# A change to a kernel

A Trainium2 kernel in raw Bass. Each change is traced through the code before it is run; then its result is given, and at the end why.

## The inputs

From the reference program:

~~~python
D_MODEL = 1024
BATCH = 1
SEQ = 256
DEPTH = 1
CHUNK = 64
P_DIM = 256
SB_HEAD_DIM = 64
SB_WIDTH = 3 * D_MODEL // 8
SB_HEADS = SB_WIDTH // SB_HEAD_DIM
SB_QBLOCK = 128
ML_HEADS = 4
ML_WIDTH = 3 * D_MODEL // 8
ML_HEAD_DIM = ML_WIDTH // ML_HEADS
CONV_K = 4
SGU_WIDTH = D_MODEL - SB_WIDTH - ML_WIDTH
SGU_GROUPS = 4
SGU_GROUP_DIM = SGU_WIDTH // SGU_GROUPS
SGU_BLOCK = 128
IN_SPLITS = (SB_WIDTH, SB_WIDTH, SB_WIDTH, ML_WIDTH, ML_WIDTH, ML_WIDTH, ML_WIDTH, ML_HEADS, ML_HEADS, SGU_WIDTH, SGU_WIDTH)
N_IN = 3 * SB_WIDTH + 4 * ML_WIDTH + 2 * ML_HEADS + 2 * SGU_WIDTH
N_GROUPS = 4
EXPERTS_PER_GROUP = 8
N_EXPERTS = N_GROUPS * EXPERTS_PER_GROUP
TOP_K = 2
D_EXPERT = D_MODEL // 4
MOE_BLOCK = 512
EPS = 1e-6
F32 = jnp.float32
CONV_WIDTH = D_MODEL
CONV_TAPS = 31
DIFF_HEADS = 8
DIFF_HEAD_DIM = 64
DIFF_V_DIM = 2 * DIFF_HEAD_DIM
QK_WIDTH = DIFF_HEADS * 2 * DIFF_HEAD_DIM
ATTN_WIDTH = DIFF_HEADS * DIFF_V_DIM
ROPE_THETA = 500000.0
Q_BLOCK = 128
TOP_K_2 = 8
def setup_inputs(seed=0):
    out = dict(first_inputs(seed))
    for name, value in second_inputs(seed + 1).items():
        if name != "x":
            out[name + "_2"] = value
    return out
def setup_inputs(seed=0):
    import zlib
    import numpy as np
    out = dict(_drawn_inputs(seed))
    spreads = {}
    factors = {'conv_b': 3.664,
     'igate_b': 46.644,
     'sgu_ln_b': 3.869,
     'router_gb': 3.415,
     'router_eb': 2.961,
     'ple_norm_g': 2.904,
     'norm1_g_2': 2.667,
     'conv_dw_b_2': 4.176,
     'conv_ln_g_2': 3.118,
     'conv_ln_b_2': 7.364,
     'b_pw2_2': 5.397,
     'q_norm_g_2': 4.268,
     'k_norm_g_2': 5.502,
     'lambda_q1_2': 124.96,
     'lambda_k1_2': 124.312,
     'lambda_q2_2': 7.469,
     'lambda_k2_2': 4.346,
     'subln_g_2': 2.757}
    for name, (base, spread) in spreads.items():
        noise = np.random.default_rng([zlib.crc32(name.encode()), seed]).standard_normal(out[name].shape)
        drawn = base * np.exp(spread * noise) if base else spread * noise
        out[name] = __import__('jax').numpy.asarray(drawn.astype(out[name].dtype))
    for name, factor in factors.items():
        out[name] = (out[name] * factor).astype(out[name].dtype)
    return out
~~~

## The kernel

This version passes the check below. Parts that the changes do not touch are left out, as marked.

~~~python
import contextlib
import math
import numpy as np
import concourse.bass as bass
from concourse import mybir
F32 = mybir.dt.float32
I32 = mybir.dt.int32
BF16 = mybir.dt.bfloat16
F32R = mybir.dt.float32r
ALU = mybir.AluOpType
ACT = mybir.ActivationFunctionType
AX = mybir.AxisListType
P = 128
T = 256
TT = T // P
D = 1024
KC = D // P
EPS = 1e-6
RING = 6
SLOT = KC * 512
SBW, SBH, SBD = 384, 6, 64
MLW, MLH, MLD = 384, 4, 96
SGW, SGG, SGD = 256, 4, 64
CONV_K = 4
TAPS = 31
AH, AD = 8, 64
# ... lines 27 to 56 left out
    before = eng.value_load(m.lst[0:1, 2 * m.N - 1:2 * m.N], min_val=0, max_val=MAX_EXTRA * m.N)
# ... lines 58 to 61 left out
def moe_sp(sp, m, ev, start=True):
# ... lines 63 to 99 left out
def moe_act(act, m, ev, ps):
# ... lines 101 to 106 left out
    def one(g, r):
# ... lines 108 to 114 left out
        act.activation(m.ys[:, 0:512], ps[:, BD, :], ACT.Copy, scale=m.sc[:, 1:2]).then_inc(ev(m.p + "ya"), 1)
# ... lines 116 to 154 left out
        dve.tensor_scalar(m.S, m.iota[:, T:2 * T], m.sc[:, 0:1], None, ALU.is_equal).then_inc(ev(m.p + "S"), 1)
# ... lines 156 to 245 left out
def route_lists_dve(dve, m, ev, ps):
# ... lines 247 to 255 left out
    dve.tensor_copy(m.count, b[:, 2 * E:3 * E])
    dve.drain()
    dve.tensor_scalar(m.pos, m.pos, -1.0, None, ALU.add)
    c = m.count.rearrange("p (n h) -> p n h", h=2)
# ... lines 260 to 286 left out
def build_program(nc, A, out):
    ctx = contextlib.ExitStack()
    with ctx:
        def sb(name, shape, dt=F32):
            return ctx.enter_context(nc.sbuf_tensor(name, shape, dt))
        sems = {}
        def ev(name):
            if name not in sems:
                sems[name] = nc.alloc_semaphore(name=name)
            return sems[name]
        def renew():
            old = [name for name in sems if not name.startswith("w_in")]
            nc.clear_and_free_semaphores([sems.pop(name) for name in old])
        BIG, FAR = 1e30, 3e38
        loose = dict(allow_small_or_imprecise_dtypes=True)
        ring = sb("ring", [P, RING, SLOT])
        x_tm = sb("x_tm", [P, TT, D])
        hn_tm = sb("hn_tm", [P, TT, D])
        hT = sb("hT", [P, KC, T])
        ident = sb("ident", [P, P])
        ntri = sb("ntri", [P, P])
        nones = sb("nones", [P, P])
        sel4 = sb("sel4", [MLH, MLH, P])
        selq = sb("selq", [P, P])
        rows = sb("rows", [N_ROWS, P])
        cols = sb("cols", [P, N_ROWS])
        rows96 = sb("rows96", [40, MLD])
        cols96 = sb("cols96", [MLD, 40])
        gate_w = sb("gate_w", [P, KC, 2 * MLH])
        gate_b = sb("gate_b", [MLH, 2])
        stat = sb("stat", [P, 64])
        eps_c = sb("eps_c", [P, 1])
        EPSC = eps_c[:, 0:1]
        parts = sb("parts", [P, TT, D], F32R)
        slot_tok = sb("slot_tok", [P, T], F32R)
        mod = nc.dram_tensor("mod", [1, 6 * D], F32, kind="Internal").ap()
# ... lines 323 to 328 stand in the diff
        tri = sb("tri", [P, P])
        lst = sb("lst", [1, 320], I32)
        ps = ctx.enter_context(nc.psum_tensor("ps", [P, 8, 512], F32))
        WORK = 16032
        work = sb("work", [P, WORK])
        def carver(at=0):
            at = [at]
            def take(name, shape):
                n = 1
                for d in shape[1:]:
                    n *= d
                v = work[0:shape[0], at[0]:at[0] + n]
                at[0] += n
                assert at[0] <= WORK, (name, at[0])
                if len(shape) == 3:
                    v = v.rearrange("p (a b) -> p a b", a=shape[1])
                if len(shape) == 4:
                    v = v.rearrange("p (a b c) -> p a b c", a=shape[1], b=shape[2])
                return v
            return take
        mb = carver()
        qaT = mb("qaT", [P, 3, T])
        kaT = mb("kaT", [P, 3, T])
        va = mb("va", [P, TT, SBW])
        convbuf = mb("convbuf", [P, 2 * MLH * (T + CONV_K - 1)])
        cT = convbuf[0:MLD].rearrange("p (j t) -> p j t", j=2 * MLH)
        qkT = mb("qkT", [MLD, 2 * MLH, T])
        vba = mb("vba", [P, TT, MLH, MLD + 1])
        ob = mb("ob", [P, TT, MLW])
        uv = mb("uv", [P, TT, 2, SGW])
# ... lines 359 to 361 left out
        scratch = mb("scratch", [P, TT, D])
# ... lines 363 to 371 left out
        def moe_buffers(prefix, E):
# ... lines 373 to 381 left out
            m.count = take("count", [P, E])
# ... lines 383 to 385 left out
            m.tok3 = take("tok3", [P, 3 * TT, D // 2]).bitcast(BF16)
# ... lines 387 to 393 left out
            m.ys = take("ys", [P, D])
# ... lines 395 to 398 left out
            m.view_d = lambda slot: slot_view(slot, 4, D)
# ... lines 400 to 404 left out
        bc1 = m1.take("bc1", [P, D])
# ... lines 406 to 414 left out
        pg = m1.take("pg", [P, TT, D])
# ... lines 416 to 419 left out
        def load_d(w):
            def load(eng, slot, h, e, sem):
                eng.dma_start(slot_view(slot, 4, D)[:, 2 * h:2 * h + 2, :],
# ... lines 423 to 431 left out
        v_tm = mc("v_tm", [P, TT, D])
        gc = mc("gc", [P, TT, D])
# ... lines 434 to 437 left out
        qg = mc("qg", [P, 2, AD])
        subg = mc("subg", [P, 2 * AD])
        lqk = mc("lqk", [P, 4, AD])
        st2 = mc("st2", [P, 128])
        rot = mc("rot", [P, 2, TT, 8])
        lnm = mc("lnm", [P, T])
        qk_sq = qT.rearrange("p a b -> p (a b)").rearrange("p (t d) -> p t d", t=TT)
        gc_c = gc.rearrange("p t d -> p (t d)").rearrange("p (c t) -> p c t", c=KC)
        aT = mc("aT", [P, 3 * P])
        q_tm, k_tm, o_tm = kT.rearrange("p a b -> p (a b)").rearrange("p (t d) -> p t d", t=TT), hn_tm, hn_tm
        ga = uT.rearrange("p a b -> p (a b)")[:, 0:TT * D].rearrange("p (t d) -> p t d", t=TT)
# ... lines 449 to 452 left out
        bcs = qT.rearrange("p a b -> p (a b)")[:, 0:D]
        posi = sb("posi", [P, TT], I32)
        roti = sb("roti", [P, TT * 8], I32)
        invf = sb("invf", [P, 8])
        m2 = moe_buffers("b_", 64)
        m2.incs = (16, 16, 32)
        bc2 = m2.take("bc2", [P, 3, D])
# ... lines 460 to 495 left out
            for par in range(2):
                for r, x in enumerate(m.slots[par]):
                    slot_total[x] += m.incs[r] * m.N // 2
                    slot_user[x] = (m.p + "acc", 1)
            n_loads += 3 * m.N
        L_IN = [add_load(colblock(w_in, c * 384, 384), KC, 384, "proj", n)
                for c, n in enumerate((5, 8, 10, 14, 18, 20, 22))]
        L_IN.append(add_load(colblock(w_in, 2696, 512), KC, 512, "proj", 24))
        L_ADA = [add_load(colblock(A["w_ada_2"][0], n * 512, 512), KC, 512, "ada_part", n + 1) for n in range(12)]
        L_OUT = [add_load(colblock(A["w_out"][0], n * 512, 512), KC, 512, "o_proj", 2 * n + 2) for n in range(2)]
        N_MIX = len(loads)
        add_moe(m1)
        L_PLE = [add_load(colblock(A["ple_gate_w"][0], n * 512, 512), KC, 512, "ple_g", 2 * n + 2) for n in range(2)]
        L_PROJ = add_load(A["ple_proj_w"][0].rearrange("(k p) n -> p k n", p=P), 2, D, "ple_p", 4)
        w_in2 = A["w_in_2"][0]
        def cols2(c, by, value):
            return add_load(colblock(w_in2, 512 * c, 512), KC, 512, by, value)
        L_A = [cols2(c, "u_proj", v) for c, v in ((0, 8), (2, 8), (1, 16), (3, 16))]
        L_QKV = [cols2(4 + c, "qkv", 2 * c + 2) for c in range(6)]
        L_G = [cols2(10 + c, "gates2", 2 * c + 2) for c in range(4)]
        L_PW = [add_load(colblock(A["w_pw2_2"][0], n * 512, 512), KC, 512, "pw", 2 * n + 2) for n in range(2)]
        L_O2 = [add_load(colblock(A["w_out_2"][0], n * 512, 512), KC, 512, "o2", 2 * n + 2) for n in range(2)]
        L_SGU = add_load(colblock(A["w_sh_gu_2"][0], 0, 512), KC, 512, "sh_gu", 4)
        L_SD = add_load(A["w_sh_down_2"][0].rearrange("(k p) n -> p k n", p=P), 2, D, "sh_d", 1)
        add_moe(m2)
        NUM = (7, 3)
        def load(sp, i):
            x = loads[i]
            if x["free"]:
# ... lines 525 to 539 stand in the diff
                kw = {} if gain is None else dict(scale=cols[:, gain + c:gain + c + 1])
                act.activation(hT[:, c, :], ps[:, 4 + c // 2, (c % 2) * T:(c % 2 + 1) * T], ACT.Copy, **kw)
            act.drain().then_inc(ev(done), 1)
        def scale_rows(dve, name, gain=None, out=hn_tm):
            dve.wait_ge(ev(name), 1)
            for t in range(TT):
                if gain is None:
                    dve.tensor_scalar(out[:, t, :], x_tm[:, t, :], stat[:, 4 + t:5 + t], None, ALU.mult)
                else:
                    dve.scalar_tensor_tensor(out[:, t, :], x_tm[:, t, :], stat[:, 4 + t:5 + t], gain, ALU.mult,
                                             ALU.mult)
        def arrived(pe, i):
            pe.wait_ge(ev(f"w_in{loads[i]['slot']}"), loads[i]["here"])
        def transposes(pe, src, bank0, name):
            for c in range(KC):
                for t in range(TT):
                    last = pe.transpose(ps[:, bank0 + c // 2, (c % 2) * T + t * P:(c % 2) * T + (t + 1) * P],
                                        src[:, t, c * P:(c + 1) * P], ident[:])
                if c % 2:
                    last.then_inc(ev(name), 1)
        with nc.Block() as first:
            @first.sync
            def _(sp):
                xv = A["x"][0].rearrange("(t p) d -> p t d", p=P)
                for t in range(TT):
                    sp.dma_start(x_tm[:, t, :], xv[:, t, :]).then_inc(ev("x_in"), 16)
                def rowdma(dst, src):
                    sp.dma_start(dst, src).then_inc(ev("rows_in"), 16)
                rowdma(rows[R_N1:R_N1 + 8, :], A["norm1_g"][0].rearrange("(c p) -> c p", p=P))
# ... lines 569 to 574 left out
                rowdma(rows96[0:32, :], A["conv_w"][0].rearrange("k (j c) -> (k j) c", c=MLD))
                rowdma(rows96[32:40, :], A["conv_b"][0].rearrange("(j c) -> j c", c=MLD))
# ... lines 577 to 587 left out
                sp.dma_start(bc1, A["norm2_g"].to_broadcast([P, D])).then_inc(ev("n2_in"), 16)
# ... lines 589 to 594 left out
                sp.dma_start(bc1, A["final_g"].rearrange("(a d) -> a d", a=1).to_broadcast([P, D])).then_inc(ev("fg_in"), 16)
# ... lines 596 to 600 left out
            @first.gpsimd
            def _(pool):
                pool.memset(ident[:], 0.0)
                pool.memset(ntri[:], -1.0)
                pool.memset(nones[:], -1.0)
                pool.memset(sel4[:], 0.0)
                pool.memset(selq[:], 0.0)
                pool.memset(eps_c[:], EPS)
                pool.drain()
                pool.affine_select(out=ident[:], in_=ident[:], compare_op=ALU.not_equal, fill=1.0, base=0,
                                   pattern=[[-1, P]], channel_multiplier=1)
                pool.affine_select(out=ntri[:], in_=ntri[:], compare_op=ALU.is_ge, fill=0.0, base=0,
                                   pattern=[[-1, P]], channel_multiplier=1)
                pool.affine_select(out=sel4[:], in_=sel4[:], compare_op=ALU.not_equal, fill=1.0, base=0,
                                   pattern=[[-1, MLH], [0, P]], channel_multiplier=1)
                sq = selq[:].rearrange("p (a c) -> p a c", a=4)
                pool.affine_select(out=selq[:], in_=selq[:], compare_op=ALU.not_equal, fill=1.0, base=0,
                                   pattern=[[0, P]], channel_multiplier=1)
                for j in range(1, 4):
                    pool.drain()
                    pool.affine_select(out=selq[:], in_=selq[:], compare_op=ALU.not_equal, fill=1.0, base=-32 * j,
                                       pattern=[[0, P]], channel_multiplier=1)
                pool.memset(cT[:, :, 0:CONV_K - 1], 0.0)
                pool.memset(vba[:, :, :, MLD:MLD + 1], 1.0)
                pool.memset(ones[:], 1.0)
                pool.memset(zero[:], 0.0)
                pool.iota(iota[:, 0:T], pattern=[[1, T]], base=0, channel_multiplier=0, **loose)
                pool.iota(iota[:, T:], pattern=[[1, T]], base=-OFF, channel_multiplier=0, **loose)
                pool.iota(tok[:], pattern=[[P, TT]], base=-OFF, channel_multiplier=1, **loose)
# ... lines 630 to 636 stand in the diff
                                       pattern=[[0, 2], [1, P]], channel_multiplier=-1).then_inc(
                                           ev("sb_masked") if strict else ev("ml_masked"), 1)
                def mod_row(n):
                    pool.wait_ge(ev("ada_out"), n + 1)
                    pool.dma_start(mod[:, n * 512:(n + 1) * 512], modst[:]).then_inc(ev("mod_out"), 16)
                for h in range(SBH):
                    pool.wait_ge(ev("sb_softplus"), h + 1)
                    keep_causal(spb[:, h % 2, :], True)
                    mod_row(2 * h)
                    pool.wait_ge(ev("sb_weights"), h + 1)
# ... lines 647 to 666 stand in the diff
                act.drain().then_inc(ev("cols_ready"), 1)
                for c in range(KC):
                    act.wait_ge(ev("h_T"), c // 2 + 1)
                    act.activation(hT[:, c, :], ps[:, c // 2, (c % 2) * T:(c % 2 + 1) * T], ACT.Copy,
                                   scale=cols[:, R_N1 + c:R_N1 + c + 1])
                act.drain().then_inc(ev("hT_ready"), 1)
                act.activation(stat[:, 16:24], cols[:, R_C:R_C + 8], ACT.Exp, scale=-1.0).then_inc(ev("c_exp"), 1)
                g = 0
                def take(dst, view, func=ACT.Copy, **kw):
                    nonlocal g
                    act.wait_ge(ev("proj"), g + 1)
                    act.activation(dst, view(ps[:, g % 4, :]), func, **kw).then_inc(ev("proj_evac"), 1)
                    g += 1
                for j in range(2):
                    take(gT[:, j, :], lambda b: b[0:MLH, 0:T], ACT.Identity, bias=gate_b[:, j:j + 1])
                for c in range(3):
                    take(qaT[:, c, :], lambda b: b[:, 0:T], ACT.Copy, scale=SBD ** -0.5)
                for c in range(3):
                    take(kaT[:, c, :], lambda b: b[:, 0:T])
                for t in range(TT):
                    take(va[:, t, :], lambda b: b[:, 0:SBW])
                for j in range(2 * MLH):
                    take(cT[:, j, CONV_K - 1:], lambda b: b[0:MLD, 0:T])
                for t in range(TT):
                    take(vba[:, t, :, 0:MLD], lambda b: b[:, 0:MLW].rearrange("p (h d) -> p h d", h=MLH))
                for t in range(TT):
                    take(ob[:, t, :], lambda b: b[:, 0:MLW], ACT.Sigmoid)
                for t in range(TT):
                    take(uv[:, t, :, :].rearrange("p a c -> p (a c)"), lambda b: b[:, :], ACT.Gelu_apprx_tanh)
                act.drain().then_inc(ev("proj_all"), 1)
                def conv_silu():
# ... lines 698 to 700 left out
                    act.dma_start(lnb[:, 0, :], A["sgu_ln_g"].to_broadcast([P, SGW])).then_inc(ev("sgu_in"), 16)
                    act.dma_start(lnb[:, 1, :], A["sgu_ln_b"].to_broadcast([P, SGW])).then_inc(ev("sgu_in"), 16)
                def gate_ln():
                    act.activation(gT[:, 2, :], gT[:, 1, :], ACT.Abs)
                    act.drain()
                    act.activation(gT[:, 3, :], gT[:, 2, :], ACT.Exp, scale=-1.0)
                    act.drain()
                    act.activation(gT[:, 4, :], gT[:, 3, :], ACT.Ln, bias=1.0).then_inc(ev("f_ln"), 1)
                def ada(n):
                    act.wait_ge(ev("ada_part"), n + 1)
                    if n >= 1:
                        act.wait_ge(ev("ada_bc"), n)
                    act.copy(adap[:], ps[:, 2, :]).then_inc(ev("ada_row"), 1)
                for h in range(SBH):
                    zb = ps[:, 4 + h % 2, 0:3 * P]
                    act.wait_ge(ev("sb_z"), h + 1)
                    if h >= 2:
                        act.wait_ge(ev("sb_softplus"), h - 1)
                    act.activation(spt[:, h % 2, :], zb, ACT.Abs)
                    act.drain()
                    act.activation(spt[:, h % 2, :], spt[:, h % 2, :], ACT.Exp, scale=-1.0)
                    act.drain()
                    act.activation(spt[:, h % 2, :], spt[:, h % 2, :], ACT.Ln, bias=1.0).then_inc(ev("sb_ln"), 1)
                    ada(2 * h)
                    act.wait_ge(ev("sb_r"), h + 1)
                    if h >= 2:
                        act.wait_ge(ev("sb_y"), h - 1)
                    act.activation(amt[:, h % 2, :], zb, ACT.Exp).then_inc(ev("sb_weights"), 1)
                    ada(2 * h + 1)
                    if h == 1:
                        gate_ln()
                    if h == 2:
                        conv_silu()
                    if h == 4:
                        act.wait_ge(ev("g_scan"), 1)
                        act.activation(gT[:, 6, :], gT[:, 6, :], ACT.Exp).then_inc(ev("g_exp"), 1)
# ... lines 737 to 751 stand in the diff
                    bb = ps[:, 6, (h % 2) * T:(h % 2 + 1) * T]
# ... lines 753 to 761 stand in the diff
                                   scale=cols[:, R_YG + c:R_YG + c + 1])
                act.drain().then_inc(ev("yT_ready"), 1)
                norm(act, "h1_ready", "rstd2")
                chunks_out(act, "h2_T", "h2T_ready")
                part_out(act, m1, ev, 0)
                act.wait_ge(ev("g_shift"), 1)
                for t in range(TT):
                    act.activation(gr[:, t, :], gl[:, t, :], ACT.Exp, accum_out=stat[:, 16 + t:17 + t])
                act.drain().then_inc(ev("g_expd"), 1)
                part_out(act, m1, ev, 1)
                act.wait_ge(ev("e_shift"), 1)
                act.activation(er, er, ACT.Exp).then_inc(ev("e_expd"), 1)
                part_out(act, m1, ev, 2)
                moe_act(act, m1, ev, ps)
                norm(act, "h3_ready", "rstd3")
                chunks_out(act, "h3_T", "h3T_ready", R_PLE)
                act.wait_ge(ev("p_T"), 1)
                act.copy(pT.rearrange("p a b -> p (a b)"), ps[:, 0, :]).then_inc(ev("pT_ready"), 1)
                for n in range(2):
                    for t in range(TT):
                        act.wait_ge(ev("ple_g"), 2 * n + t + 1)
                        act.activation(pg[:, t, n * 512:(n + 1) * 512], ps[:, 4 + 2 * n + t, :], ACT.Sigmoid).then_inc(
                            ev("ple_sig"), 1)
                norm(act, "h4_ready", "rstd4")
            @first.vector
            def _(dve):
                dve.wait_ge(ev("rstd1"), 1)
                dve.memset(gT[:, 7, :], 1.0)
                for t in range(TT):
                    dve.tensor_scalar(hn_tm[:, t, :], x_tm[:, t, :], stat[:, 4 + t:5 + t], None,
                                      ALU.mult).then_inc(ev("hn1"), 1)
                dve.wait_ge(ev("c_exp"), 1)
                dve.tensor_scalar_add(stat[:, 16:24], stat[:, 16:24], 1.0)
                dve.drain()
                dve.reciprocal(stat[:, 16:24], stat[:, 16:24])
                dve.drain()
                dve.tensor_tensor(cact[:], cols[:, R_C:R_C + 8], stat[:, 16:24], ALU.mult)
# ... lines 799 to 849 left out
                mean = stat[:, 32:40].rearrange("p (t g) -> p t g", t=TT)
                var = stat[:, 24:32].rearrange("p (t g) -> p t g", t=TT)
                sq = hn_tm[:, 0, 0:TT * SGW].rearrange("p (t g c) -> p t g c", t=TT, g=SGG)
                full = [P, TT, SGG, SGD]
                dve.tensor_reduce(mean, v4, AX.X, ALU.add)
                dve.drain()
                dve.tensor_scalar(mean, mean, 1.0 / SGD, None, ALU.mult)
# ... lines 857 to 861 left out
                dve.tensor_reduce(var, sq, AX.X, ALU.add).then_inc(ev("sgu_var"), 1)
                dve.wait_ge(ev("sgu_rstd"), 1)
# ... lines 864 to 866 left out
                dve.tensor_tensor(v3, v3, lnb[:, 0:1, :].to_broadcast([P, TT, SGW]), ALU.mult)
                dve.drain()
                dve.tensor_tensor(v3, v3, lnb[:, 1:2, :].to_broadcast([P, TT, SGW]), ALU.add).then_inc(ev("sgu_v"), 1)
# ... lines 870 to 873 left out
                for h in range(MLH):
# ... lines 875 to 878 left out
                    dve.scalar_tensor_tensor(spb[:, h % 2, :], ps[:, 4 + h % 2, 0:3 * P], MLD ** -0.5,
# ... lines 880 to 887 left out
                yc = hn_tm[:, :, SBW + MLW:D]
# ... lines 889 to 894 left out
                sumsq(stat[:, 24:26], yc, hn_tm[:, :, 0:SGW], None).then_inc(ev("yc_ss"), 1)
                dve.wait_ge(ev("yc_rstd"), 1)
                for t in range(TT):
                    dve.tensor_scalar(yc[:, t, :], yc[:, t, :], stat[:, 24 + t:25 + t], None, ALU.mult)
                dve.drain()
                dve.wait_ge(ev("sb_y"), SBH)
                ya = hn_tm[:, :, 0:SBW]
                for t in range(TT):
                    dve.tensor_copy(ya[:, t, :], ps[:, t, 0:SBW])
                dve.drain()
                sumsq(stat[:, 24:26], ya, hn_tm[:, :, SBW:SBW + MLW], None).then_inc(ev("ya_ss"), 1)
                dve.wait_ge(ev("ya_rstd"), 1)
                for t in range(TT):
                    dve.tensor_scalar(ya[:, t, :], ya[:, t, :], stat[:, 24 + t:25 + t], None, ALU.mult)
                dve.drain().then_inc(ev("ya_done"), 1)
                dve.wait_ge(ev("ml_y"), MLH)
                hb = hn_tm[:, :, SBW:SBW + MLW].rearrange("p t (h d) -> p t h d", h=MLH)
                den = stat[:, 40:48].rearrange("p (t h) -> p t h", t=TT)
                num = [ps[:, NUM[t], 0:MLH * (MLD + 1)].rearrange("p (h d) -> p h d", h=MLH) for t in range(TT)]
                for t in range(TT):
                    dve.tensor_copy(den[:, t, :], num[t][:, :, MLD])
# ... lines 916 to 920 left out
                dve.reciprocal(stat[:, 40:48], stat[:, 40:48])
                dve.drain()
                for t in range(TT):
                    dve.tensor_tensor(hb[:, t], num[t][:, :, 0:MLD], den[:, t, :].unsqueeze(2).to_broadcast([P, MLH, MLD]),
                                      ALU.mult)
                dve.drain()
                for t in range(TT):
                    dve.tensor_tensor(scratch[:, t, 0:MLW], hn_tm[:, t, SBW:SBW + MLW], hn_tm[:, t, SBW:SBW + MLW], ALU.mult)
                dve.drain()
                for t in range(TT):
                    dve.tensor_reduce(stat[:, 24 + 4 * t:28 + 4 * t],
                                      scratch[:, t, 0:MLW].rearrange("p (h d) -> p h d", h=MLH), AX.X, ALU.add)
                dve.drain().then_inc(ev("yb_ss"), 1)
                dve.wait_ge(ev("yb_rstd"), 1)
                for t in range(TT):
                    dve.tensor_tensor(hb[:, t], hb[:, t],
                                      stat[:, 24 + 4 * t:28 + 4 * t].unsqueeze(2).to_broadcast([P, MLH, MLD]), ALU.mult)
                dve.drain()
                dve.tensor_tensor(hn_tm[:, :, SBW:SBW + MLW], hn_tm[:, :, SBW:SBW + MLW], ob, ALU.mult)
# ... lines 940 to 947 left out
                scale_rows(dve, "rstd2", bc1)
# ... lines 949 to 989 left out
                dve.tensor_reduce(stat[:, 18:20], m1.gate, AX.X, ALU.add)
                dve.drain()
                dve.tensor_tensor(stat[:, 18:20], stat[:, 18:20], stat[:, 16:18], ALU.mult)
                dve.drain()
                dve.reciprocal(stat[:, 18:20], stat[:, 18:20])
                dve.drain()
                for t in range(TT):
                    dve.tensor_scalar(m1.gate[:, t, :], m1.gate[:, t, :], stat[:, 18 + t:19 + t], None, ALU.mult)
# ... lines 998 to 1005 left out
                scale_rows(dve, "rstd3")
# ... lines 1007 to 1017 left out
                scale_rows(dve, "rstd4", bc1, x_tm)
                dve.drain().then_inc(ev("x1_ready"), 1)
            @first.tensor
            def _(pe):
# ... lines 1022 to 1024 left out
                pe.transpose(ps[0:MLD, 7, 64:104], rows96[:], ident[0:40, 0:40]).then_inc(ev("rows_T"), 1)
# ... lines 1026 to 1041 left out
                for i, (kind, m) in enumerate([("T", P), ("T", P), ("tok", 0), ("T", MLD), ("T", MLD), ("tok", 0), ("tok", 0),
# ... lines 1043 to 1048 left out
                    else:
                        n = w.shape[2]
# ... lines 1051 to 1136 left out
                for t in range(TT):
                    for gg in range(SGG):
                        c = t * SGW + gg * SGD
                        last = pe.matmul(ps[:, 2, c:c + SGD], sgwT[:, gg, :], uv[:, t, 1, gg * SGD:(gg + 1) * SGD],
                                         start=True, stop=True)
                last.then_inc(ev("sgu_mix"), 1)
                def ml_y(h):
                    a = spb[:, h % 2, :]
                    o = slice(h * (MLD + 1), (h + 1) * (MLD + 1))
# ... lines 1146 to 1206 left out
        with nc.Block() as second:
            @second.sync
            def _(sp):
                def small(dst, src, name="c2_in"):
                    sp.dma_start(dst, src).then_inc(ev(name), 16)
                def vec(v, n=D):
                    return v.to_broadcast([P, n])
                small(bcn[:, 0:D], vec(A["norm1_g_2"]), "n3_in")
                small(bcn[:, D:2 * D], vec(mod[:, D:2 * D]), "n3_in")
                small(bcs, vec(mod[:, 0:D]), "n3_in")
# ... lines 1217 to 1221 left out
                small(qg[:, 0, :], vec(A["q_norm_g_2"], AD))
                small(qg[:, 1, :], vec(A["k_norm_g_2"], AD))
                small(subg, vec(A["subln_g_2"], 2 * AD))
                for j, nm in enumerate(("lambda_q1_2", "lambda_k1_2", "lambda_q2_2", "lambda_k2_2")):
                    small(lqk[:, j, :], vec(A[nm], AD))
# ... lines 1227 to 1232 left out
                sp.wait_ge(ev("at_s"), AH)
                sp.dma_start(bcu[:, 0, :], vec(A["b_pw2_2"])).then_inc(ev("bcu_in"), 16)
                sp.dma_start(bcu[:, 1, :], vec(mod[:, 2 * D:3 * D])).then_inc(ev("bcu_in"), 16)
                for i in L_PW + L_O2 + [L_SGU, L_SD]:
                    load(sp, i)
                moe_sp(sp, m2, ev)
                sp.wait_ge(ev("h5_ready"), 1)
                small(bc2[:, 0, :], vec(A["norm2_g_2"]), "n4_in")
                small(bc2[:, 1, :], vec(mod[:, 4 * D:5 * D]), "n4_in")
                small(bc2[:, 2, :], vec(mod[:, 3 * D:4 * D]), "n4_in")
                small(rw2, A["w_router_2"][0].rearrange("(k p) n -> p k n", p=P), "rw2_in")
                small(rb2, vec(A["router_bias_2"], 64), "rw2_in")
                sp.wait_ge(ev("h6_ready"), 1)
                sp.dma_start(bc2[:, 0, :], vec(mod[:, 5 * D:6 * D])).then_inc(ev("g2_in"), 16)
                moe_sp(sp, m2, ev, False)
                for t in range(TT):
                    for n in range(2):
                        sp.wait_ge(ev("out_ready"), 2 * t + n + 1)
                        sp.dma_start(out[0].rearrange("(t p) d -> p t d", p=P)[:, t, n * 512:(n + 1) * 512],
                                     out_tm[:, t, n * 512:(n + 1) * 512]).then_inc(ev("stored"), 16)
                sp.wait_ge(ev("stored"), 64)
            @second.gpsimd
            def _(pool):
                pool.memset(uT[:, :, 0:UPAD], 0.0)
                pool.memset(cmask, 0.0)
                for j in range(ROT):
                    pool.memset(invf[:, j:j + 1], float(np.float32(THETA) ** np.float32(-j / ROT)))
                pool.drain()
                blk = cmask.rearrange("p (a c) -> p a c", a=3)[:, 0:3:2, :]
# ... lines 1262 to 1267 stand in the diff
            def _(act):
                norm(act, None, "rstd5")
                act.wait_ge(ev("dw_T"), 1)
                act.copy(dwc.rearrange("p c k -> p k c"), ps[:, 0, 0:248].rearrange("p (k c) -> p k c", c=KC))
                act.copy(cc, ps[:, 0, 256:280])
                act.drain().then_inc(ev("dw_ready"), 1)
                chunks_out(act, "h5_T", "h5T_ready")
                for c in range(KC):
                    act.wait_ge(ev("u_proj"), 2 * c + 2)
                    act.activation(gc_c[:, c, :], ps[:, 2 * (c % 2) + 1, 0:T], ACT.Sigmoid)
                    act.copy(uT[:, c, UPAD:], ps[:, 2 * (c % 2), 0:T])
                    act.drain().then_inc(ev("u_out"), 1)
                for g in range(12):
                    act.wait_ge(ev("qkv"), g + 1)
                    dst = (q_tm, k_tm, v_tm)[g // 4]
                    act.copy(dst[:, g % 2, (g % 4) // 2 * 512:(g % 4) // 2 * 512 + 512], ps[:, 4 + g % 4, :]).then_inc(
                        ev("qkv_out"), 1)
                    if g == 3:
                        act.drain()
                        act.activation(qk_sq, q_tm, ACT.Square).then_inc(ev("qk_sq"), 1)
                act.drain()
                act.wait_ge(ev("ang"), 1)
                act.activation(rot.rearrange("p a t j -> p (a t j)"), rot.rearrange("p a t j -> p (a t j)"),
# ... lines 1291 to 1305 stand in the diff
                        act.copy(dst[:, c, :], ps[:, 4 + c // 2, (c % 2) * T:(c % 2 + 1) * T])
                    act.drain().then_inc(ev("qkT_ready"), 1)
                def weights(h):
                    act.wait_ge(ev("at_max"), h + 1)
                    for mp in range(2):
                        for t, (a, b) in enumerate(((0, P), (P, 3 * P))):
                            v = pbuf[:, h % 2, mp, a:b]
                            j = 4 * (h % 2) + 2 * mp + t
                            act.activation(v, v, ACT.Exp, scale=AD ** -0.5, bias=st2[:, 72 + j:73 + j],
                                           accum_out=st2[:, 80 + j:81 + j])
                    act.drain().then_inc(ev("at_p"), 1)
                def gate_out(g):
                    act.wait_ge(ev("gates2"), g + 1)
                    dst = (gc, ga)[g // 4]
                    act.copy(dst[:, g % 2, (g % 4) // 2 * 512:(g % 4) // 2 * 512 + 512], ps[:, g % 2, :]).then_inc(
                        ev("gates2_out"), 1)
                weights(0)
                act.wait_ge(ev("cen"), 1)
                act.activation(gc_c, convT, ACT.Square).then_inc(ev("c_sq"), 1)
                for h in range(AH):
                    if h + 1 < AH:
                        weights(h + 1)
                    if h == 0:
                        act.wait_ge(ev("c_ss"), 1)
                        act.activation(lnm, ps[:, 1, 0:T], ACT.Ln, scale=1.0 / D, bias=EPSC)
                        act.drain()
                        act.activation(lnm, lnm, ACT.Exp, scale=-0.5).then_inc(ev("c_rstd"), 1)
                    gate_out(h)
                    act.wait_ge(ev("at_T"), h + 1)
                    act.copy(aT, ps[:, 2, 0:3 * P]).then_inc(ev("at_Te"), 1)
                    if h == 0:
                        act.wait_ge(ev("c_norm"), 1)
                        for c in range(KC):
# ... lines 1339 to 1348 stand in the diff
                norm(act, "h5_ready", "rstd6")
                chunks_out(act, "h6_T", "h6T_ready")
                part_out(act, m2, ev, 0)
                for t in range(TT):
                    act.wait_ge(ev("router2"), t + 1)
                    act.activation(scr[:, t, :], ps[:, t, 0:64], ACT.Sigmoid).then_inc(ev("scores"), 1)
                part_out(act, m2, ev, 1)
                for k in range(2):
                    act.wait_ge(ev("sh_gu"), k + 1)
                    act.activation(shs[:, k, :], ps[:, 4 + k, 0:T], ACT.Silu).then_inc(ev("sh_silu"), 1)
                part_out(act, m2, ev, 2)
                moe_act(act, m2, ev, ps)
            @second.vector
            def _(dve):
                def modulated(name, bc, sc, sh):
                    dve.scalar_tensor_tensor(sc, sc, 1.0, bc, ALU.add, ALU.mult)
                    dve.drain()
                    scale_rows(dve, name, sc)
                    dve.drain()
                    for t in range(TT):
                        dve.tensor_tensor(hn_tm[:, t, :], hn_tm[:, t, :], sh, ALU.add)
                dve.wait_ge(ev("n3_in"), 48)
                modulated("rstd5", bcn[:, 0:D], bcn[:, D:2 * D], bcs)
                dve.drain().then_inc(ev("hn5_ready"), 1)
                dve.wait_ge(ev("c2_in"), 16 * 14)
                dve.wait_ge(ev("c2_consts"), 1)
                posf = st2[:, 66:68]
                dve.tensor_copy(posf, posi[:])
                dve.drain()
# ... lines 1378 to 1380 left out
                turns = st2[:, 96:112].rearrange("p (t j) -> p t j", t=TT)
# ... lines 1382 to 1400 left out
                lp = st2[:, 64:66]
# ... lines 1402 to 1420 left out
                def qk_norm(j, x):
                    dve.wait_ge(ev("qkv_out"), 4 * j + 4)
                    xs = x[:].rearrange("p t (g d) -> p (t g) d", d=AD)
                    s32 = st2[:, 32 * j:32 * j + 32]
                    dve.wait_ge(ev("qk_sq"), j + 1)
                    dve.tensor_reduce(s32, qk_sq.rearrange("p t (g d) -> p (t g) d", d=AD), AX.X, ALU.add).then_inc(
                        ev("qk_ss"), 1)
                    dve.wait_ge(ev("qk_rstd"), j + 1)
                    dve.tensor_tensor(xs, xs, s32.unsqueeze(2).to_broadcast([P, 32, AD]), ALU.mult)
                    dve.drain()
                    dve.tensor_tensor(xs, xs, qg[:, j:j + 1, :].to_broadcast([P, 32, AD]), ALU.mult)
# ... lines 1432 to 1434 left out
                    for t in range(TT):
                        xt = x[:, t, :].rearrange("p (g d) -> p g d", d=AD)
# ... lines 1437 to 1451 left out
                qk_norm(1, k_tm)
                dve.wait_ge(ev("lam_exp"), 1)
                nlam = st2[:, 68:69]
# ... lines 1455 to 1458 left out
                def maxima(h):
                    dve.wait_ge(ev("at_s"), h + 1)
                    for mp in range(2):
                        for t, (a, b) in enumerate(((0, P), (P, 3 * P))):
                            j = 4 * (h % 2) + 2 * mp + t
                            dve.tensor_tensor_reduce(out=pbuf[:, h % 2, mp, a:b], in0=ps[:, 4 + 2 * (h % 2) + mp, a:b],
                                                     in1=cmask[:, a:b], scale=1.0, scalar=-3e38, op0=ALU.add, op1=ALU.max,
                                                     accum_out=st2[:, 72 + j:73 + j])
                    j = 72 + 4 * (h % 2)
                    dve.drain()
                    dve.tensor_scalar(st2[:, j:j + 4], st2[:, j:j + 4], -AD ** -0.5, None, ALU.mult).then_inc(ev("at_max"), 1)
                maxima(0)
                dve.wait_ge(ev("c_sum"), 1)
                dve.tensor_scalar(lnm, ps[:, 0, 0:T], 1.0 / D, None, ALU.mult)
# ... lines 1473 to 1475 left out
                for h in range(AH):
# ... lines 1477 to 1486 left out
                    dve.reciprocal(st2[:, j:j + 4], st2[:, j:j + 4])
                    dve.drain()
                    dve.tensor_scalar(st2[:, j + 2:j + 4], st2[:, j + 2:j + 4], nlam, None, ALU.mult)
                    dve.drain()
                    for t, (a, b) in enumerate(((0, P), (P, 3 * P))):
                        p1 = pbuf[:, h % 2, 1, a:b]
                        dve.tensor_scalar(p1, p1, st2[:, j + 2 + t:j + 3 + t], None, ALU.mult)
                    dve.drain()
                    for t, (a, b) in enumerate(((0, P), (P, 3 * P))):
                        p0, p1 = pbuf[:, h % 2, 0, a:b], pbuf[:, h % 2, 1, a:b]
                        last = dve.scalar_tensor_tensor(p0, p0, st2[:, j + t:j + t + 1], p1, ALU.mult, ALU.add)
# ... lines 1498 to 1505 left out
                    dve.tensor_reduce(st2[:, 0:16].rearrange("p (t h) -> p t h", t=TT)[:, :, h], osq, AX.X, ALU.add)
                dve.drain().then_inc(ev("o_ss"), 1)
                of = o_tm[:].rearrange("p t (h d) -> p (t h) d", d=2 * AD)
                gf = ga[:].rearrange("p t (h d) -> p (t h) d", d=2 * AD)
                dve.wait_ge(ev("o_rstd"), 1)
                dve.tensor_tensor(of, of, st2[:, 0:16].unsqueeze(2).to_broadcast([P, 16, 2 * AD]), ALU.mult)
                dve.drain()
                dve.tensor_tensor(of, of, subg.unsqueeze(1).to_broadcast([P, 16, 2 * AD]), ALU.mult)
# ... lines 1514 to 1538 left out
                modulated("rstd6", bc2[:, 0, :], bc2[:, 1, :], bc2[:, 2, :])
# ... lines 1540 to 1578 left out
                dve.tensor_reduce(stat[:, 18:20], m2.gate, AX.X, ALU.add)
                dve.drain()
                dve.reciprocal(stat[:, 18:20], stat[:, 18:20])
                dve.drain()
                for t in range(TT):
                    dve.tensor_scalar(m2.gate[:, t, :], m2.gate[:, t, :], stat[:, 18 + t:19 + t], ROUTED_SCALE, ALU.mult, ALU.mult)
# ... lines 1585 to 1601 left out
            def _(pe):
# ... lines 1603 to 1634 left out
                for j, x in enumerate((q_tm, k_tm)):
# ... lines 1636 to 1640 left out
                def scores(h):
                    if h >= 2:
                        pe.wait_ge(ev("at_max"), h - 1)
                    for mp in range(2):
                        b, bank = AD * mp, ps[:, 4 + 2 * (h % 2) + mp, :]
                        q, k = qT[b:b + AD, h, :], kT[b:b + AD, h, :]
# ... lines 1647 to 1655 left out
                    product(ps[:, g % 2, :], tok_tile(g % 2), lambda k: w[:, k, :], "gates2")
# ... lines 1657 to 1725 left out
def kernel(**inputs):
# ... lines 1727 to 1732 left out
    for name in INPUTS:
        a = _np.ascontiguousarray(inputs[name])
        arrays["in_" + name] = a
        aps[name] = nc.dram_tensor("in_" + name, a.shape, _mybir.dt.from_np(a.dtype), kind="ExternalInput").ap()
    out = nc.dram_tensor("out_x", (1, T, D), F32, kind="ExternalOutput").ap()
# ... lines 1738 to 1740 left out
~~~

## The check

Each version is built for the chip and then run in the instruction-level simulator with its race detector on. The run must end, and the outputs must be finite and agree with the reference within bounds. A version can fail by a data race, a semaphore race, a deadlock, NaN or inf, wrong values, a read of memory that it has not written, or a refusal by the build. The simulator fills memory that was never written with NaN and refuses most reads of bytes that still belong to an earlier tile.

## Change 1, to the kernel above

~~~diff
--- before.py
+++ after.py
@@ -323,6 +323,7 @@
         cact = sb("cact", [P, KC])
         crep = sb("crep", [P, KC, 32])
         iota = sb("iota", [P, 2 * T])
+        mhalf = sb("mhalf", [P, 32])
         tok = sb("tok", [P, TT])
         ones = sb("ones", [P, 192])
         zero = sb("zero", [P, P])
@@ -525,15 +526,19 @@
                 sp.wait_ge(ev(x["free"][0]), x["free"][1])
             sp.dma_start(x["dst"], x["src"]).then_inc(ev(f"w_in{x['slot']}"), 16)
         def norm(act, ready, name):
-            act.preload_act_table(ACT.Ln)
             if ready:
                 act.wait_ge(ev(ready), 1)
             for t in range(TT):
                 act.activation(parts[:, t, :], x_tm[:, t, :], ACT.Square, accum_out=stat[:, t:t + 1])
-            act.drain()
-            act.activation(stat[:, 2:4], stat[:, 0:2], ACT.Ln, scale=1.0 / D, bias=EPSC)
-            act.drain()
-            act.activation(stat[:, 4:6], stat[:, 2:4], ACT.Exp, scale=-0.5).then_inc(ev(name), 1)
+            act.drain().then_inc(ev(name + "_ss"), 1)
+        def root(pool, out, sums, width, ready, name, count=1):
+            pool.wait_ge(ev(ready), count)
+            pool.tensor_scalar(out, sums, 1.0 / width, EPS, ALU.mult, ALU.add)
+            pool.drain()
+            pool.tensor_tensor(out, out, mhalf[:, 0:out.shape[1]], ALU.pow)
+            pool.drain().then_inc(ev(name), 1)
+        def norm_root(pool, name):
+            root(pool, stat[:, 4:6], stat[:, 0:2], D, name + "_ss", name)
         def chunks_out(act, name, done, gain=None):
             for c in range(KC):
                 act.wait_ge(ev(name), c // 2 + 1)
@@ -630,7 +635,9 @@
                 pool.drain()
                 pool.affine_select(out=tri[:], in_=ones[:, 0:P], compare_op=ALU.is_ge, fill=0.0, base=-1,
                                    pattern=[[1, P]], channel_multiplier=-1)
+                pool.memset(mhalf[:], -0.5)
                 pool.drain().then_inc(ev("consts"), 1)
+                norm_root(pool, "rstd1")
                 def keep_causal(buf, strict):
                     blk = buf.rearrange("p (a c) -> p a c", a=3)[:, 0:3:2, :]
                     pool.affine_select(out=blk, in_=blk, compare_op=ALU.is_ge, fill=0.0, base=-1 if strict else 0,
@@ -647,20 +654,25 @@
                     keep_causal(amt[:, h % 2, :], True)
                     mod_row(2 * h + 1)
                 for h in range(MLH):
+                    if h == 2:
+                        root(pool, stat[:, 24:32], stat[:, 24:32], SGD, "sgu_var", "sgu_rstd")
                     pool.wait_ge(ev("ml_decay"), h + 1)
                     keep_causal(dmt[:, h % 2, :], False)
+                root(pool, stat[:, 24:26], stat[:, 24:26], SGW, "yc_ss", "yc_rstd")
+                root(pool, stat[:, 24:26], stat[:, 24:26], SBW, "ya_ss", "ya_rstd")
+                root(pool, stat[:, 24:32], stat[:, 24:32], MLD, "yb_ss", "yb_rstd")
+                norm_root(pool, "rstd2")
                 pool.wait_ge(ev("h2_ready"), 1)
                 moe_pool(pool, m1, ev)
+                norm_root(pool, "rstd3")
+                norm_root(pool, "rstd4")
             @first.scalar
             def _(act):
                 act.wait_ge(ev("consts"), 1)
                 act.wait_ge(ev("x_in"), 32)
                 for t in range(TT):
                     act.activation(parts[:, t, :], x_tm[:, t, :], ACT.Square, accum_out=stat[:, t:t + 1])
-                act.drain()
-                act.activation(stat[:, 2:4], stat[:, 0:2], ACT.Ln, scale=1.0 / D, bias=EPSC)
-                act.drain()
-                act.activation(stat[:, 4:6], stat[:, 2:4], ACT.Exp, scale=-0.5).then_inc(ev("rstd1"), 1)
+                act.drain().then_inc(ev("rstd1_ss"), 1)
                 act.wait_ge(ev("rows_T"), 1)
                 act.copy(cols[:], ps[:, 7, 0:N_ROWS])
                 act.copy(cols96[:], ps[0:MLD, 7, 64:104])
@@ -737,15 +749,7 @@
                 act.wait_ge(ev("g_T"), 1)
                 act.copy(gcol, ps[:, 2, 0:16].rearrange("p (t c) -> p t c", t=TT))
                 act.drain().then_inc(ev("gcol_ready"), 1)
-                def rstd(n, ready, name, width):
-                    act.preload_act_table(ACT.Ln)
-                    act.wait_ge(ev(ready), 1)
-                    act.activation(stat[:, 24:24 + n], stat[:, 24:24 + n], ACT.Ln, scale=1.0 / width, bias=EPSC)
-                    act.drain()
-                    act.activation(stat[:, 24:24 + n], stat[:, 24:24 + n], ACT.Exp, scale=-0.5).then_inc(ev(name), 1)
                 for h in range(MLH):
-                    if h == 2:
-                        rstd(8, "sgu_var", "sgu_rstd", SGD)
                     act.wait_ge(ev("ml_m"), h // 2 + 1)
                     if h >= 2:
                         act.wait_ge(ev("ml_p"), h - 1)
@@ -753,9 +757,6 @@
                     act.activation(dmt[:, h % 2, 0:T], bb, ACT.Exp, bias=gcol[:, 0, h:h + 1])
                     act.activation(dmt[:, h % 2, T:T + P], bb[:, P:T], ACT.Exp, bias=gcol[:, 1, h:h + 1])
                     act.drain().then_inc(ev("ml_decay"), 1)
-                rstd(2, "yc_ss", "yc_rstd", SGW)
-                rstd(2, "ya_ss", "ya_rstd", SBW)
-                rstd(8, "yb_ss", "yb_rstd", MLD)
                 for c in range(KC):
                     act.wait_ge(ev("y_T"), c // 2 + 1)
                     act.activation(hT[:, c, :], ps[:, 4 + c // 2, (c % 2) * T:(c % 2 + 1) * T], ACT.Copy,
@@ -1262,6 +1263,11 @@
                 pool.affine_select(out=blk, in_=blk, compare_op=ALU.is_ge, fill=-1e30, base=0,
                                    pattern=[[0, 2], [-1, P]], channel_multiplier=1)
                 pool.drain().then_inc(ev("c2_consts"), 1)
+                norm_root(pool, "rstd5")
+                for j in range(2):
+                    root(pool, st2[:, 32 * j:32 * j + 32], st2[:, 32 * j:32 * j + 32], AD, "qk_ss", "qk_rstd", j + 1)
+                root(pool, st2[:, 0:16], st2[:, 0:16], 2 * AD, "o_ss", "o_rstd")
+                norm_root(pool, "rstd6")
                 pool.wait_ge(ev("h6_ready"), 1)
                 moe_pool(pool, m2, ev)
             @second.scalar
@@ -1291,15 +1297,9 @@
                                ACT.Sin).then_inc(ev("rot_ready"), 1)
                 act.wait_ge(ev("lam_dot"), 1)
                 act.activation(st2[:, 64:66], st2[:, 64:66], ACT.Exp).then_inc(ev("lam_exp"), 1)
-                for j in range(2):
-                    s32 = st2[:, 32 * j:32 * j + 32]
-                    act.preload_act_table(ACT.Ln)
-                    act.wait_ge(ev("qk_ss"), j + 1)
-                    if j == 0:
-                        act.activation(qk_sq, k_tm[:], ACT.Square).then_inc(ev("qk_sq"), 1)
-                    act.activation(s32, s32, ACT.Ln, scale=1.0 / AD, bias=EPSC)
-                    act.drain()
-                    act.activation(s32, s32, ACT.Exp, scale=-0.5).then_inc(ev("qk_rstd"), 1)
+                act.wait_ge(ev("qk_ss"), 1)
+                act.activation(qk_sq, k_tm[:], ACT.Square).then_inc(ev("qk_sq"), 1)
+                act.wait_ge(ev("qk_ss"), 2)
                 for j, dst in enumerate((qT, kT)):
                     for c in range(KC):
                         act.wait_ge(ev("qk_T"), 4 * j + c // 2 + 1)
@@ -1339,10 +1339,7 @@
                             act.activation(convT[:, c, :], convT[:, c, :], ACT.Silu, scale=cc[:, KC + c:KC + c + 1],
                                            bias=cc[:, 2 * KC + c:2 * KC + c + 1])
                         act.drain().then_inc(ev("s_ready"), 1)
-                act.wait_ge(ev("o_ss"), 1)
-                act.activation(st2[:, 0:16], st2[:, 0:16], ACT.Ln, scale=1.0 / (2 * AD), bias=EPSC)
                 act.drain()
-                act.activation(st2[:, 0:16], st2[:, 0:16], ACT.Exp, scale=-0.5).then_inc(ev("o_rstd"), 1)
                 for gt in (ga, gc):
                     act.activation(gt, gt, ACT.Sigmoid).then_inc(ev("gates_sig"), 1)
                 chunks_out(act, "y2_T", "y2T_ready")
~~~

### Trace

1. Hunks in order.
   - New `mhalf` [P, 32].
   - `norm` loses its Ln/Exp pair and increments `name + "_ss"` from a drain. `root` and `norm_root` are new on GpSimd.
   - The first pool block gets the memset of `mhalf`, the roots for `rstd1`, `sgu_rstd`, `yc_rstd`, `ya_rstd`, `yb_rstd` and `rstd2`, then `rstd3` and `rstd4` after `moe_pool`.
   - The first scalar block loses the pair for `rstd1` and four `rstd(...)` calls with their waits.
   - The second pool block gets `rstd5`, two `qk_rstd`, `o_rstd` and `rstd6`.
   - The second scalar block keeps the k square and both `qk_ss` waits, and loses the `o_ss` wait and pair.

2. Space. `mhalf` adds 32*4 = 128 bytes per partition. Printed `sb` tensors in bytes: ring 98304; x_tm, hn_tm, hT, parts 32768; ident, ntri, nones, selq, rows, zero, tri 3584; sel4 2048; cols about 256 (N_ROWS is not printed, and its PSUM span ends by column 64); rows96, cols96, gate_w, gate_b 808; stat and eps_c 260; slot_tok 1024; cact, crep, iota 3104; tok and ones 776; lst 1280; work 64128; posi, roti, invf 104. The total is about 208444, then 208572. The Trainium skill gives about 208 KiB usable, 212992 bytes. Left-out lines may hold small tensors, so the exact margin is open; about 4.4 KB stands above the printed ones.

3. Operands of `root`. `tensor_scalar(out, sums, 1.0/width, EPS, mult, add)` and `tensor_tensor(out, out, mhalf[:, 0:n], pow)` use fp32 SBUF tensors only, so the GpSimd ban on PSUM is not touched. Widths n are 2, 8, 2, 2, 8, 2, 2, 2, then 2, 32, 32, 16, 2; the maximum equals the 32 columns of `mhalf`. Every `out` is two-dimensional, so `out.shape[1]` is that count. Whether `pow` is accepted in this GpSimd instruction is not stated by the Trainium skill; that question stays open as a build risk.

4. Are `mhalf` and the intermediate written before they are read? `pool.memset(mhalf[:], -0.5)` precedes `pool.drain().then_inc(ev("consts"), 1)`, and `norm_root(pool, "rstd1")` comes afterwards. Within `root`, a drain separates the two operations and another carries the increment. Each Q7 core also reads only its own 16 partitions. The second block uses the same tensor and nothing printed rewrites it.

5. `rstd1` chain. Scalar waits `consts` and `x_in`, writes stat[:, 0:2], drains and increments `rstd1_ss`. Pool has already signalled `consts`, so there is no cycle. Pool writes stat[:, 4:6] and increments `rstd1` to 1, which DVE awaits. Columns 2:4 are no longer written; no printed reader remains.

6. Later norms. For `rstd2`, scalar rewrites stat[:, 0:2] after `h1_ready`, which DVE gives after `rstd1` and `yb_rstd`, hence after pool read the old sums. Pool overwrites stat[:, 4:6] only after `rstd2_ss`, and DVE's `rstd1` reads lie before `h1_ready`. The same loop serves `rstd3`, `rstd4` and `rstd6`. In `scale_rows(dve, "rstd4", bc1, x_tm)` DVE overwrites x_tm in place; scalar's read of x_tm completes at the drain before `rstd4_ss`, so the chain through pool orders it.

7. Pool order in the mLSTM loop. h=0 waits `ml_decay` 1 and masks; h=1 waits 2 and masks; h=2 now waits `sgu_var` before `ml_decay` 3. Could this starve DVE? Formerly scalar, after increment 2 of `ml_decay`, waited `sgu_var` before producing 3, so mask 3 already depended on `sgu_var`. No new edge into mask 1 or 2 appears. h=3 adds nothing. `yc_ss` is awaited after all four masks, so DVE can finish its head loop first.

8. Scalar now runs h=2 without the `sgu_var` stop. Its write to dmt slot 0 still follows `act.wait_ge(ev("ml_p"), h - 1)` = 1, and its read of bank 6 follows `ml_m` 2. The lines that increment those are left out, but the waits guarding slot and bank are retained. After h=3 it waits `y_T` before writing hT and reading banks 4 to 7, so the three removed stops do not stand in for that wait.

9. stat[:, 24:32] in sequence: DVE writes var, `sgu_var`, pool roots 8 columns, `sgu_rstd`; DVE writes 24:26, `yc_ss`, pool, `yc_rstd`; then `ya`; then eight columns for `yb`, with `dve.drain().then_inc(ev("yb_ss"), 1)`. DVE waits for each result before its next write. Widths SGD, SGW, SBW and MLD match the removed calls.

10. q/k norm. DVE's first reduce gives `qk_ss` 1. Pool takes st2[:, 0:32] and gives `qk_rstd` 1, while scalar squares k_tm into `qk_sq` after the same value 1, so the buffer is free. The k copies were followed by `act.drain()`. DVE then waits `qk_sq` 2 and gives `qk_ss` 2; pool handles st2[:, 32:64]. `qk_sq` aliases qT: would scalar fill qT while DVE still reduces k's squares? `act.wait_ge(ev("qk_ss"), 2)` remains in front of the qT copies, so that ends it. The lambda Exp touches st2[:, 64:66], disjoint from both roots.

11. Attention output. Pool waits `o_ss` after both q/k roots, works on st2[:, 0:16], width 2*AD = 128 as before. Scalar's Sigmoid over ga and gc now may start while DVE is still in its head loop. Data in both come from `gate_out(0..7)` on scalar itself, and the retained `act.drain()` covers the read after write. Could a DVE temporary such as `osq` share them? Its declaration is left out; however the loop already stores gc at h=0..3 and ga at h=4..7 for use afterwards, so a temporary still used by DVE at h=7 would destroy the saved gates. Older users of gc as squares end at `c_ss`, before `gate_out(0)`. The following `chunks_out` still waits on `y2_T`.

12. Progress of pool in the second block: `c2_consts` is signalled before `rstd5`, the `rstd5` sum needs only scalar, and the waits `qk_ss` 1, 2, `o_ss`, `rstd6_ss`, `h6_ready` follow DVE's and scalar's own order. No cycle. Every new `_ss` name is incremented once, and the two `qk_ss` increments both come from DVE.

13. Values: mean plus 1e-6 raised to -0.5 equals exp(-0.5 ln(mean + eps)), with a positive base, so NaN has no source. Dropping `preload_act_table` leaves table loads to the build, which places a load before activations that need one.

14. No fault follows from the printed lines. The riskiest new access is Sigmoid on ga and gc ahead of `o_ss`, closed by scalar's own copies and the kept drain; the q-buffer reuse is closed by the kept wait for `qk_ss` 2. The leftover doubt is acceptance of `pow` on GpSimd, then the unseen share of SBUF. The forecast is a pass.

Verdict before the run: it passes the check (chance of passing: 84 in 100).

### Result

The version passed the check. It also gave the right result on a Trainium2 chip.

## Why change 1 passed

A near version failed with a data race:

~~~text
RaceCondition: Single-core race (core 0)
READ(work) without proper synchronization with prior op WRITE(work) which is Activation instruction #318, but this READ is only synchronized with Activation instructions through #317.
Prior Instruction I-4442 : ACT TensorCopy wait:S[gates2]>=8 out=[dt.float32@work_set+1536:[[16032, 128], [1, 512]]] in=[dt.float32@ps_set+512:[[4096, 128], [1, 512]]]  update:S[gates2_out]++1
Current Instruction I-4445 : ACT Activation out=[dt.float32@work_set:[[16032, 128], [1, 2048]]] in=[dt.float32@work_set:[[16032, 128], [1, 2048]], 0, 1, 0] func=ActivationFunctionType.Sigmoid  update:S[gates_sig]++1
~~~

From that version to this one:

~~~diff
--- before.py
+++ after.py
@@ -1340,4 +1340,5 @@
                                            bias=cc[:, 2 * KC + c:2 * KC + c + 1])
                         act.drain().then_inc(ev("s_ready"), 1)
+                act.drain()
                 for gt in (ga, gc):
                     act.activation(gt, gt, ACT.Sigmoid).then_inc(ev("gates_sig"), 1)
~~~

The easiest place to break was the gate Sigmoid. The last head, h=7, calls `gate_out(7)`, which copies into `ga`. No call of `weights` comes after that copy, so no drain from that helper follows. The removed `o_ss` block had a wait for `o_ss` and one `act.drain()` between Ln and Exp, and each of the two also ordered the `ga` copies before `act.activation(gt, gt, ACT.Sigmoid)`. This version keeps the drain while the two activations around it go.

The near version lacks just that line. Its message pairs I-4442, which waits `gates2` >= 8 and writes `work` from 1536 for 512 elements, with I-4445, which reads `work` from 0 for 2048. That matches g=7: t=1 gives 1024, column half 1 gives 512, and the PSUM source at 512 is bank 1. Activation #318 was not covered, only those through #317.

The deciding rule comes from the message: a later Activation read is not ordered by its place on the queue alone. The Trainium skill's account of VectorE says that AWS's compiler treats a same-engine read after write as needing a semaphore, and reports a stale ScalarE accumulator output used as `scale`. No chip run of this large-tile pair without the drain is shown.

The other moved work keeps its handshakes: each root waits for its sums and signals from a drain, and `act.wait_ge(ev("qk_ss"), 2)` still guards the shared q buffer.

The trace in hindsight. The forecast was right. Step 11 decided it: it tied the Sigmoid to the copies of `gate_out` and named the kept drain as the cover, which is the pair in the near version's message. The SBUF total of step 2 recounts to about 208444, then about 208572 bytes, with about 4,300 left. The passes settle its open share of SBUF and the doubt of step 3 about `pow` on GpSimd, on simulator and chip. Steps 6, 7, 8 and 12 rest in part on left-out lines for the DVE and TensorE order, and step 11 for where `osq` lies; the clean race check agrees with them.

To carry over. When a block of ScalarE activations is removed or moved to another engine, check whether a wait or a drain inside it also ordered earlier writes of that engine before a later read of the same buffer, and trace the last loop trip, after which no helper drain may follow.
